# Two layers of gated linear attention, pooled windows and half-step gated FFNs

A Trainium2 kernel in raw Bass, and a series of changes to it. Each change is traced through the code, then its result is given.

The sync engine streams weight pieces into `raw`, the Pool engine splits each into `w_hi` and `w_lo`, and the tensor engine multiplies them with split activations into the four PSUM pairs `PS[0]` to `PS[3]`. Each of the two trips over `l` runs an FFN, a norm, a mixer, a norm, a second FFN and a third norm, with activations kept feature-major in `X`, `x_hi` and `x_lo`. In the mixer four heads share two 128-row tiles each for q and k in `qk`, the even heads on rows 0 to 63 and the odd heads on rows 64 to 127. Scores are formed by a diagonal product and seven levels, gathered by the vector engine in `acc_a` and `acc_t`, and consumed by `attend`. All order between engines comes from semaphores that only count up, with most waits in the layer loop scaled by `l`.

## The inputs

The reference program's inputs, by name, type and shape:

~~~text
x: float32 [1, 512, 1024]
meta_tokens: float32 [16, 1024]
ffn1_w_gate: float32 [2, 1024, 2816]
ffn1_w_up: float32 [2, 1024, 2816]
ffn1_w_down: float32 [2, 2816, 1024]
ln1_g: float32 [2, 1024]
ln1_b: float32 [2, 1024]
w_in: float32 [2, 1024, 2064]
w_gate_up: float32 [2, 16, 256]
b_gate: float32 [2, 256]
w_pool: float32 [2, 4, 128, 128]
pool_scale: float32 [2, 512]
gla_norm_g: float32 [2, 512]
w_out: float32 [2, 1024, 1024]
ln2_g: float32 [2, 1024]
ln2_b: float32 [2, 1024]
ffn2_w_gate: float32 [2, 1024, 2816]
ffn2_w_up: float32 [2, 1024, 2816]
ffn2_w_down: float32 [2, 2816, 1024]
ln3_g: float32 [2, 1024]
ln3_b: float32 [2, 1024]
~~~

## The kernel

This version passes the check below. Parts that the changes do not touch are left out, as marked.

~~~python
from contextlib import ExitStack
import concourse.bass as bass
from concourse import mybir
F32 = mybir.dt.float32
F32R = mybir.dt.float32r
I32 = mybir.dt.int32
ALU = mybir.AluOpType
ACT = mybir.ActivationFunctionType
P = 128
D = 1024
SEQ = 512
DEPTH = 2
META = 16
T = SEQ + META
HALF = T // 2
KC = D // P
FF = 2816
MT = FF // P
PHASES = ((0, 8), (8, 8), (16, 6))
POOL_W = 512
GROUPS = 4
KEY_W = 256
HEADS = 4
DK = 64
DV = 128
RANK = 16
GATE_TEMP = 16.0
WINDOWS = (2, 4, 8, 16)
ALPHA = (2.0 * DEPTH) ** 0.25
LN_EPS = 1e-5
RMS_EPS = 1e-6
SLOTS = 4
RAWS = 2
TILES = 8
PIECE = TILES * P
CH = 128
NCH = SEQ // CH
TAIL = NCH * CH
LEVELS = (64, 32, 16, 8, 4, 2, 1)
FFN_PIECES = 2 * MT + len(PHASES) * KC
MIX_IN = 16
MIX_OUT = 8
LAYER_PIECES = 2 * FFN_PIECES + MIX_IN + MIX_OUT
IN_TILES = (4, 5, 6, 7, 8, 9, 10, 11, 0, 1, 2, 3, 12, 13, 14, 15)
C_LN = 0
C_BG = 48
C_PS = 50
C_GN = 54
C_WP = 64
C_GU = C_WP + GROUPS * P
C_GL = C_GU + KEY_W
C_ALL = C_GL + KC * RANK
STREAM = 36
DVE_MIX = 0
GROUPS_ORDER = ([("q", 0), ("q", 1), ("k", 0), ("k", 1)] + [("v", h) for h in range(4)]
# ... lines 56 to 58 left out
def gate_piece(l, f, m):
    phase = max(p for p, (m0, _) in enumerate(PHASES) if m0 <= m)
    return l * LAYER_PIECES + (f * (FFN_PIECES + MIX_IN + MIX_OUT) + 2 * m + KC * phase + 1)
def down_piece(l, f, p, mo):
    return l * LAYER_PIECES + (f * (FFN_PIECES + MIX_IN + MIX_OUT) + 2 * sum(PHASES[p]) + KC * p + mo + 1)
# ... lines 64 to 74 left out
def build(nc, x_t, stream, params, out_t):
    ctx = ExitStack()
    with ctx:
        def sb(name, shape, dt=F32, where=ctx):
            return where.enter_context(nc.sbuf_tensor(name, shape, dt))
        def sem(name):
            return ctx.enter_context(nc.semaphore(name))
# ... lines 82 to 84 left out
        X = sb("X", [P, KC, T])
# ... lines 86 to 126 left out
        win = sb("win", [P, 2, T])
        v_tok = sb("v_tok", [P, HEADS, NCH, DV])
        v_tail = sb("v_tail", [META, HEADS, DV])
        kd_tok = sb("kd_tok", [P, 2, NCH, CH])
        state = sb("state", [P, 2, NCH, DV])
        s_r = sb("s_r", [P, HEADS, T])
        glr = sb("glr", [RANK, T])
        PS = [ctx.enter_context(nc.psum_tensor(f"PS{i}", [P, 2, 512], F32)) for i in range(4)]
        def pair(i):
            return PS[i][:, :, 0:HALF]
        def halves(ap):
            return ap.rearrange("p (a b) -> p a b", a=2)
        names = """x_loaded par_loaded consts consts_dve masks raw_hi split_done piece_done out_stored setup row_sync
            silu_done prod_done h_hi_done h_lo_done down_evac
            resid_done sq_done s1_done s2_done mean_acc msq_acc mean_sq_done var_done std_done rstd_done mr_done
            xmul_done xhat_done x_hi_done x_full_done x_lo_done init_hi
            pw_acc out_acc qkv_evac u_evac w_evac sr_evac wop_evac glr_acc glr_done z_acc zb_done abs_done en_done
            ln_done b_step b_done arg_step arg_done exp_done qe_done kdec_done ktqt_step ktqt_done lev_acc lev_evac
            diag_acc diag_evac tdiag_acc tdiag_evac vtr_acc v_tok_done v_tail_done ktr_acc kd_tok_done
            u_acc s_step s_done pool_step pool_done wsplit_step o_acc o_done osq_done ms_acc rms_std o_step o_fin
            o_hi_done o_lo_done acc_zero""".split()
        S = {n: sem(n) for n in names}
        raw_full = [sem(f"raw_full{i}") for i in range(RAWS)]
        block = ctx.enter_context(nc.Block())
        LN_PER = 3
        def wait_stream(eng, l, idx):
            name, value = stream_ready(l, idx)
            eng.wait_ge(S[name], value)
        @block.sync
        def _(sp):
            for k in range(KC):
                sp.dma_start(X[:, k, :], x_t[k * P:(k + 1) * P, :]).then_inc(S["x_loaded"], 16)
            for n in range(RAWS):
                sp.dma_start(raw[:, n, :], stream[0, n]).then_inc(raw_full[n], 16)
            with sp.Fori(1, DEPTH * LAYER_PIECES // RAWS) as i:
                for n in range(RAWS):
                    sp.wait_ge(S["split_done"], i * RAWS + (n - RAWS + 1))
                    sp.dma_start(raw[:, n, :], stream[i, n]).then_inc(raw_full[n], 16)
            for k in range(KC):
                sp.wait_ge(S["x_full_done"], DEPTH * LN_PER * KC - KC + k + 1)
                sp.dma_start(out_t[k * P:(k + 1) * P, :], X[:, k, META:T]).then_inc(S["out_stored"], 16)
            sp.wait_ge(S["out_stored"], 16 * KC)
        @block.gpsimd
        def _(pool):
            def split(slot, full, free, done):
                r = slot % RAWS
                pool.wait_ge(S["masks"], 1)
                pool.wait_ge(raw_full[r], full)
                if free is not None:
                    pool.wait_ge(S["piece_done"], free)
                pool.wait_ge(S["split_done"], done)
                nc.gpsimd.tensor_copy(w_hi[:, slot, :], raw[:, r, :]).then_inc(S["raw_hi"], 1)
            def split_rest(slot, done):
                r = slot % RAWS
                pool.wait_ge(S["raw_hi"], done)
                nc.gpsimd.tensor_tensor(w_lo[:, slot, :], raw[:, r, :], w_hi[:, slot, :].bitcast(F32),
                                        ALU.subtract).then_inc(S["split_done"], 1)
            nc.gpsimd.memset(level_mask[:, :, :], 1).then_inc(S["consts"], 1)
            nc.gpsimd.memset(ident_mask[:, :], 0).then_inc(S["consts"], 1)
            nc.gpsimd.memset(ident[:, :], 0.0).then_inc(S["consts"], 1)
            pool.wait_ge(S["consts"], 3)
            n = 3
            for m in (ident_mask, ident):
                nc.gpsimd.affine_select(out=m[:, :], in_=m[:, :], compare_op=ALU.not_equal, fill=1.0, base=0,
                                        pattern=[[-1, P]], channel_multiplier=1).then_inc(S["consts"], 1)
            n += 2
            for i, s in enumerate(LEVELS):
                m = level_mask[:, i, :].rearrange("p (b s) -> p b s", s=s)
                nb = CH // 2 // s
                nc.gpsimd.affine_select(out=m, in_=m, compare_op=ALU.is_ge, fill=0.0, base=0,
                                        pattern=[[-2 * s, nb], [0, s]], channel_multiplier=1).then_inc(S["consts"], 1)
                n += 1
                pool.wait_ge(S["consts"], n)
                nc.gpsimd.affine_select(out=m, in_=m, compare_op=ALU.is_ge, fill=0.0, base=s - 1,
                                        pattern=[[2 * s, nb], [0, s]], channel_multiplier=-1).then_inc(S["consts"], 1)
                n += 1
                pool.wait_ge(S["consts"], n)
            nc.gpsimd.memset(acc_t[:, :, :], 0.0).then_inc(S["masks"], 1)
            for n in range(SLOTS):
                split(n, 16 * (n // RAWS + 1), None, n)
# ... lines 207 to 220 left out
        def _(pe):
            def tile_products(ps, slot, t, k, rhs_hi, rhs_lo, first, last, half):
                hi = w_hi[:, slot, t * P:(t + 1) * P]
                lo = w_lo[:, slot, t * P:(t + 1) * P]
# ... lines 225 to 229 left out
            def product(ps, slot, rhs_hi, rhs_lo, n, t0=0, k0=0):
                for k in range(n):
                    for half in range(2):
                        m = tile_products(ps, slot, t0 + k, k0 + k, rhs_hi, rhs_lo, k == 0, k == n - 1, half)
                return m
            def ffn(l, f):
                F22, FP, FD = l * 44 + 22 * f, l * LAYER_PIECES + f * (FFN_PIECES + MIX_IN + MIX_OUT), \
                    l * 32 + 16 * f
                LN = l * LN_PER + 2 * f
                piece = 0
                for p, (m0, nm) in enumerate(PHASES):
                    last_phase = p == len(PHASES) - 1
                    prev = 16 * 0
                    def gate_up(i, first, base):
                        for j in range(4):
                            m = i * 2 + (m0 + j // 2)
                            pe.wait_ge(S["split_done"], FP + i * 4 + (base + j + 1))
                            if not first:
                                pe.wait_ge(S["silu_done" if j % 2 == 0 else "prod_done"], F22 + m - 1)
                            elif p > 0:
                                pe.wait_ge(S["down_evac"], FD + (8 * (p - 1) + 4 + j + 1))
                            product(j, j, x_hi, x_lo, KC).then_inc(S["piece_done"], 1)
                    if p == 0:
                        for j in range(3):
                            pe.wait_ge(S["split_done"], FP + (j + 1))
                        for k in range(KC):
                            pe.wait_ge(S["x_lo_done"], LN * KC + (k + 1))
                            for j in range(3):
                                for half in range(2):
                                    m = tile_products(j, j, k, k, x_hi, x_lo, k == 0, k == KC - 1, half)
                                if k == KC - 1:
                                    m.then_inc(S["piece_done"], 1)
                        pe.wait_ge(S["split_done"], FP + 4)
                        product(3, 3, x_hi, x_lo, KC).then_inc(S["piece_done"], 1)
                    else:
                        gate_up(0, True, piece)
                    with pe.Fori(1, nm // 2) as i:
                        gate_up(i, False, piece)
                    piece += 2 * nm
                    for mo in range(KC):
                        j = mo % 4
                        pe.wait_ge(S["split_done"], FP + (piece + mo + 1))
                        if mo < 4:
                            pe.wait_ge(S["silu_done" if j % 2 == 0 else "prod_done"],
                                       F22 + (m0 + nm - 1 + mo // 2))
                        elif last_phase:
                            pe.wait_ge(S["resid_done"], LN * KC + (mo - 3))
                        else:
                            pe.wait_ge(S["down_evac"], FD + (8 * p + mo - 3))
                        for k in range(nm):
                            if mo == 0:
                                pe.wait_ge(S["h_lo_done"], F22 + (m0 + k + 1))
                            for half in range(2):
                                m = tile_products(j, (piece + mo) % 4, k, k, h_hi, h_lo, k == 0, k == nm - 1, half)
                        m.then_inc(S["piece_done"], 1)
                    piece += KC
            def ln_stats(LN):
# ... lines 287 to 305 left out
            def mixer(l):
                FP = l * LAYER_PIECES + FFN_PIECES
                LN = l * LN_PER + 1
                for j in range(2):
                    pe.wait_ge(S["split_done"], FP + (j + 1))
                pe.wait_ge(S["par_loaded"], l * 16 + 16)
                for k in range(KC):
                    pe.wait_ge(S["x_lo_done"], LN * KC + (k + 1))
                    for j in range(2):
                        for half in range(2):
                            m = tile_products(j, j, k, k, x_hi, x_lo, k == 0, k == KC - 1, half)
                        if k == KC - 1:
                            m.then_inc(S["piece_done"], 1)
                    for half in range(2):
                        m = nc.tensor.matmul(PS[2][0:RANK, half, 0:HALF], par[:, C_GL + k * RANK:C_GL + (k + 1) * RANK],
# ... lines 321 to 323 left out
                def project(idx):
                    pe.wait_ge(S["split_done"], FP + (pieces[0] + 1))
                    group_free(l, idx - 2)
                    product(idx % 2, pieces[0] % 4, x_hi, x_lo, KC).then_inc(S["piece_done"], 1)
                    pieces[0] += 1
                def pool_product(idx, g):
# ... lines 330 to 333 left out
                                             ft[:, g % 2, half * HALF:(half + 1) * HALF], start=True, stop=True)
                    m.then_inc(S["pw_acc"], 1)
                def gate_logits():
                    pe.wait_ge(S["glr_done"], l + 1)
                    for t in range(2):
                        for half in range(2):
                            m = nc.tensor.matmul(PS[2 + t][:, half, 0:HALF],
                                                 par[0:RANK, C_GU + t * P:C_GU + (t + 1) * P],
                                                 glr[:, half * HALF:(half + 1) * HALF], start=True, stop=True)
                        m.then_inc(S["z_acc"], 1)
                def rows(h):
                    return slice((h % 2) * DK, (h % 2 + 1) * DK)
                def even_tails(product):
                    product(0)
                    product(2).then_inc(S["row_sync"], 1)
                def odd_tails(product):
                    product(1)
                    return product(3)
                def diagonal():
                    pe.wait_ge(S["qkv_evac"], l * 8 + 4)
                    pe.wait_ge(S["zb_done"], l * 2 + 2)
                    for h in range(HEADS):
                        for c in range(NCH):
                            tok = slice(c * CH, (c + 1) * CH)
                            m = nc.tensor.matmul(PS[2 + h % 2][:, h // 2, tok], qk[rows(h), 2 + h // 2, tok],
                                                 qk[rows(h), h // 2, tok], start=True, stop=True)
                    m.then_inc(S["diag_acc"], 1)
                def tail_diagonal(h):
                    return nc.tensor.matmul(PS[3][0:META, 0, place(h) * META:(place(h) + 1) * META],
                                            qk[rows(h), 2 + h // 2, TAIL:T], qk[rows(h), h // 2, TAIL:T],
                                            start=True, stop=True)
                def v_transpose(h):
                    pe.wait_ge(S["qkv_evac"], l * 8 + (4 + h + 1))
                    if h > 0:
                        pe.wait_ge(S["v_tok_done"], l * 4 + h)
                        pe.wait_ge(S["v_tail_done"], l * 4 + h)
                    for c in range(NCH):
                        nc.tensor.transpose(PS[3][:, 1, c * CH:(c + 1) * CH], ft[:, h % 2, c * CH:(c + 1) * CH], ident[:, :])
                    nc.tensor.transpose(PS[3][0:META, 0, 256:256 + DV], ft[:, h % 2, TAIL:T],
                                        ident[:, :]).then_inc(S["vtr_acc"], 1)
                def k_transpose(t):
                    pe.wait_ge(S["kdec_done"], l + 1)
                    if t == 0:
# ... lines 377 to 379 left out
                    for c in range(NCH):
                        m = nc.tensor.transpose(PS[3][:, 1, c * CH:(c + 1) * CH], kdec[:, t, c * CH:(c + 1) * CH], ident[:, :])
                    m.then_inc(S["ktr_acc"], 1)
                def level(i):
                    s = LEVELS[i]
                    if i == 0:
                        pe.wait_ge(S["diag_evac"], l * 2 + 2)
                    else:
                        pe.wait_ge(S["lev_evac"], l * 7 + i)
                    if s <= META // 2:
                        pe.wait_ge(S["v_tail_done"], l * 4 + 4)
                    pe.wait_ge(S["ktqt_done"], l * 7 + (i + 1))
                    tail = s <= META // 2
                    def tail_level(h):
                        return nc.tensor.matmul(PS[3][0:META, 0, place(h) * 8:(place(h) + 1) * 8],
                                                kt[rows(h), i % 2, h // 2, TAIL:T], qt[rows(h), i % 2, h // 2, 256:264],
                                                start=True, stop=True)
                    for h in range(HEADS):
                        if tail and h == 1:
                            even_tails(tail_level)
                        for c in range(NCH):
                            if tail and h == 1 and c == 0:
                                pe.wait_ge(S["row_sync"], l * 5 + (i - 1))
                            m = nc.tensor.matmul(PS[2][:, h % 2, (h // 2) * 256 + c * 64:(h // 2) * 256 + (c + 1) * 64],
                                                 kt[rows(h), i % 2, h // 2, c * CH:(c + 1) * CH],
                                                 qt[rows(h), i % 2, h // 2, c * 64:(c + 1) * 64], start=True, stop=True)
                    if tail:
                        m = odd_tails(tail_level)
                    m.then_inc(S["lev_acc"], 1)
                def chunk_updates(t):
                    pe.wait_ge(S["kd_tok_done"], l * 2 + 2)
                    if t == 1:
                        pe.wait_ge(S["s_done"], l * 2 + 1)
                    pe.wait_ge(S["consts_dve"], 1)
                    for h in (2 * t, 2 * t + 1):
                        for c in range(NCH):
                            m = nc.tensor.matmul(PS[3][rows(h), 1, c * DV:(c + 1) * DV], kd_tok[:, t, c, rows(h)],
                                                 v_tok[:, h, c, :], start=True, stop=True)
                    m.then_inc(S["u_acc"], 1)
                def attend(h):
                    ps = 2 + h % 2
                    if h < 2:
                        pe.wait_ge(S["lev_evac"], l * 7 + 7)
                        pe.wait_ge(S["s_done"], l * 2 + 2)
                    else:
                        pe.wait_ge(S["o_done"], l * 4 + (h - 1))
                    for c in range(NCH):
                        tok = slice(c * CH, (c + 1) * CH)
                        if c > 0:
                            nc.tensor.matmul(PS[ps][:, 0, tok], state[rows(h), h // 2, c - 1, :], qe[rows(h), h // 2, tok],
                                             start=True, stop=False)
                        nc.tensor.matmul(PS[ps][:, 0, tok], v_tok[:, h, c, :], acc_a[:, place(h), c, :], start=c == 0, stop=True)
                    nc.tensor.matmul(PS[ps][:, 1, 0:META], state[rows(h), h // 2, NCH - 1, :], qe[rows(h), h // 2, TAIL:T],
                                     start=True, stop=False)
                    nc.tensor.matmul(PS[ps][:, 1, 0:META], v_tail[:, h, :], acc_t[:, place(h), :], start=False,
                                     stop=True).then_inc(S["o_acc"], 1)
                def rms(h):
                    pe.wait_ge(S["osq_done"], l * 4 + (h + 1))
                    if h < 2:
                        pe.wait_ge(S["o_done"], l * 4 + (h + 3))
                    else:
                        pe.wait_ge(S["rms_std"], l * 4 + (h - 1))
                    for half in range(2):
                        m = nc.tensor.matmul(PS[2 + h % 2][:, half, 0:HALF], ones_rms[:, :],
                                             ex[:, h, half * HALF:(half + 1) * HALF], start=True, stop=True)
                    m.then_inc(S["ms_acc"], 1)
                def out_product(idx, mo, part, rhs_hi, rhs_lo):
                    piece = MIX_IN + part * 4 + mo // 2
                    if mo % 2 == 0:
                        pe.wait_ge(S["split_done"], FP + (piece + 1))
                    group_free(l, idx - 2)
                    m = product(idx % 2, piece % 4, rhs_hi, rhs_lo, 4, 4 * (mo % 2))
                    m.then_inc(S["out_acc" if mo % 2 == 0 else "piece_done"], 1)
                project(2)
                gate_logits()
                project(3)
                project(4)
                diagonal()
                project(5)
                pe.wait_ge(S["masks"], 1)
                pe.wait_ge(S["diag_evac"], l * 2 + 2)
                even_tails(tail_diagonal)
                pe.wait_ge(S["row_sync"], l * 5 + 1)
                v_transpose(0)
                odd_tails(tail_diagonal).then_inc(S["tdiag_acc"], 1)
                project(6)
                level(0)
                v_transpose(1)
                project(7)
                level(1)
                v_transpose(2)
                project(8)
                level(2)
                v_transpose(3)
                project(9)
                pool_product(10, 0)
                level(3)
# ... lines 477 to 503 left out
                for mo in range(8):
                    out_product(28 + mo, mo, 1, x_hi, x_lo)
            pe.wait_ge(S["masks"], 1)
            pe.wait_ge(S["consts_dve"], 1)
            with pe.Fori(0, DEPTH) as l:
                ffn(l, 0)
# ... lines 510 to 515 left out
        def _(act):
            def ffn(l, f):
                F22 = l * 44 + 22 * f
                for m in range(MT):
                    act.wait_ge(S["piece_done"], gate_piece(l, f, m))
                    nc.scalar.activation(halves(silu[:, :]), pair(2 * (m % 2)), ACT.Silu).then_inc(S["silu_done"], 1)
                    act.wait_ge(S["prod_done"], F22 + (m + 1))
                    ph = max(p for p, (m0, _) in enumerate(PHASES) if m0 <= m)
                    nc.scalar.activation(h_hi[:, m - PHASES[ph][0], :], prod[:, :], ACT.Copy).then_inc(S["h_hi_done"], 1)
                squares(l * LN_PER + 2 * f)
            def squares(LN):
                for k in range(KC):
                    act.wait_ge(S["resid_done"], LN * KC + (k + 1))
                    if k >= 2:
                        act.wait_ge(S["s2_done"], LN * 7 + (k - 1 if k > 2 else 1))
                    nc.scalar.activation(sq[:, k % 2, :], X[:, k, :], ACT.Square).then_inc(S["sq_done"], 1)
            def norm(LN, r):
                act.wait_ge(S["mean_acc"], LN + 1)
                nc.scalar.activation(halves(mean_sq[:, :]), pair(0), ACT.Square).then_inc(S["mean_sq_done"], 1)
                act.wait_ge(S["var_done"], LN + 1)
                nc.scalar.activation(mean_sq[:, :], var[:, :], ACT.Sqrt).then_inc(S["std_done"], 1)
                g = C_LN + 16 * r
                for k in range(KC):
                    act.wait_ge(S["xhat_done"], LN * KC + (k + 1))
                    nc.scalar.activation(x_hi[:, k, :], xhat[:, k % 2, :], ACT.Identity, bias=par[:, g + 8 + k:g + 9 + k],
                                         scale=par[:, g + k:g + k + 1]).then_inc(S["x_hi_done"], 1)
                    nc.scalar.activation(X[:, k, :], xhat[:, k % 2, :], ACT.Identity, bias=par[:, g + 8 + k:g + 9 + k],
                                         scale=par[:, g + k:g + k + 1]).then_inc(S["x_full_done"], 1)
            def mixer(l):
                def evac(idx, out, scale=1.0):
                    wait_stream(act, l, idx)
                    nc.scalar.activation(halves(out), pair(idx % 2), ACT.Copy, scale=scale).then_inc(S["qkv_evac"], 1)
                def exp_of(i):
                    act.wait_ge(S["arg_done"], l * 8 + (i + 2))
                    e = ex[:, 2 * (i % 2):2 * (i % 2) + 2, :] if LEVELS[i] <= META // 2 else \
                        ex[:, 2 * (i % 2):2 * (i % 2) + 2, 0:SEQ]
                    nc.scalar.activation(e, e, ACT.Exp, scale=1.0 / GATE_TEMP).then_inc(S["exp_done"], 1)
                def v_to_tokens(h):
                    act.wait_ge(S["vtr_acc"], l * 4 + (h + 1))
                    nc.scalar.activation(v_tok[:, h, :, :].rearrange("p c d -> p (c d)"), PS[3][:, 1, :],
                                         ACT.Copy).then_inc(S["v_tok_done"], 1)
                def k_to_tokens(t):
                    act.wait_ge(S["ktr_acc"], l * 2 + (t + 1))
                    nc.scalar.activation(kd_tok[:, t, :, :].rearrange("p c d -> p (c d)"), PS[3][:, 1, :],
                                         ACT.Copy).then_inc(S["kd_tok_done"], 1)
# ... lines 561 to 597 left out
                for h in range(HEADS):
                    act.wait_ge(S["o_done"], l * 4 + (h + 1))
                    nc.scalar.activation(ex[:, h, :], qk[:, h, :], ACT.Square).then_inc(S["osq_done"], 1)
                for h in range(HEADS):
                    act.wait_ge(S["ms_acc"], l * 4 + (h + 1))
                    nc.scalar.activation(halves(ex[:, h, :]), pair(2 + h % 2), ACT.Sqrt,
                                         bias=rms_eps[:, :]).then_inc(S["rms_std"], 1)
                for h in range(HEADS):
                    act.wait_ge(S["o_fin"], l * 4 + (h + 1))
                    nc.scalar.activation(x_hi[:, h, :], qk[:, h, :], ACT.Copy).then_inc(S["o_hi_done"], 1)
                squares(l * LN_PER + 1)
            act.dma_start(par[:, :], params[0]).then_inc(S["par_loaded"], 16)
            for k in range(KC):
                act.wait_ge(S["x_loaded"], 16 * KC)
                nc.scalar.activation(x_hi[:, k, :], X[:, k, :], ACT.Copy).then_inc(S["init_hi"], 1)
            act.wait_ge(S["consts_dve"], 1)
            act.wait_ge(S["par_loaded"], 16)
            with act.Fori(0, DEPTH) as l:
                ffn(l, 0)
# ... lines 617 to 621 left out
                act.wait_ge(S["x_full_done"], l * 24 + 24)
                act.dma_start(par[:, :], params[l + 1]).then_inc(S["par_loaded"], 16)
                act.wait_ge(S["par_loaded"], l * 16 + 32)
        @block.vector
        def _(dve):
            V = nc.vector
            def ffn(l, f):
                F22 = l * 44 + 22 * f
                down = 0
                FD = l * 48 + 24 * f
                for p, (m0, nm) in enumerate(PHASES):
                    for m in range(m0, m0 + nm):
                        dve.wait_ge(S["silu_done"], F22 + (m + 1))
                        dve.wait_ge(S["piece_done"], gate_piece(l, f, m) + 1)
                        if m > 0:
                            dve.wait_ge(S["h_lo_done"], F22 + m)
                        V.scalar_tensor_tensor(out=halves(prod[:, :]), in0=pair(2 * (m % 2) + 1), scalar=0.5,
                                               in1=halves(silu[:, :]), op0=ALU.mult, op1=ALU.mult).then_inc(S["prod_done"], 1)
                        dve.wait_ge(S["h_hi_done"], F22 + (m + 1))
                        V.tensor_tensor(h_lo[:, m - m0, :], prod[:, :], h_hi[:, m - m0, :].bitcast(F32),
                                        ALU.subtract).then_inc(S["h_lo_done"], 1)
                    if p == len(PHASES) - 1:
                        resid(l * LN_PER + 2 * f, lambda mo: ("piece_done", down_piece(l, f, p, mo)), 4)
                        break
                    for mo in range(KC):
                        dve.wait_ge(S["piece_done"], down_piece(l, f, p, mo))
                        if p == 0:
                            V.scalar_tensor_tensor(out=halves(X[:, mo, :]), in0=halves(X[:, mo, :]), scalar=ALPHA,
                                                   in1=pair(mo % 4), op0=ALU.mult, op1=ALU.add).then_inc(S["down_evac"], 1)
                        else:
                            dve.wait_ge(S["down_evac"], l * 32 + 16 * f + 8)
                            V.tensor_tensor(halves(X[:, mo, :]), halves(X[:, mo, :]), pair(mo % 4),
                                            ALU.add).then_inc(S["down_evac"], 1)
# ... lines 655 to 675 left out
            def norm(LN):
                dve.wait_ge(S["mean_sq_done"], LN + 1)
                dve.wait_ge(S["msq_acc"], LN + 1)
                V.scalar_tensor_tensor(out=halves(var[:, :]), in0=pair(1), scalar=LN_EPS, in1=halves(mean_sq[:, :]),
                                       op0=ALU.add, op1=ALU.subtract).then_inc(S["var_done"], 1)
                dve.wait_ge(S["std_done"], LN + 1)
                V.reciprocal(rstd[:, :], mean_sq[:, :]).then_inc(S["rstd_done"], 1)
                dve.wait_ge(S["rstd_done"], LN + 1)
                V.tensor_tensor(halves(mean_rstd[:, :]), pair(0), halves(rstd[:, :]), ALU.mult).then_inc(S["mr_done"], 1)
                def lo(k):
                    dve.wait_ge(S["x_full_done"], LN * KC + (k + 1))
                    V.tensor_tensor(x_lo[:, k, :], X[:, k, :], x_hi[:, k, :].bitcast(F32),
                                    ALU.subtract).then_inc(S["x_lo_done"], 1)
                for k in range(KC):
                    V.tensor_tensor(xhat[:, k % 2, :], X[:, k, :], rstd[:, :], ALU.mult).then_inc(S["xmul_done"], 1)
                    if k == 0:
                        dve.wait_ge(S["mr_done"], LN + 1)
                    dve.wait_ge(S["xmul_done"], LN * KC + (k + 1))
                    V.tensor_tensor(xhat[:, k % 2, :], xhat[:, k % 2, :], mean_rstd[:, :],
                                    ALU.subtract).then_inc(S["xhat_done"], 1)
                    if k >= 1:
                        lo(k - 1)
                lo(KC - 1)
            def mixer(l):
                pair_exp = [ex[:, 0:2, :], ex[:, 2:4, :]]
                steps = {"pool": 0, "kq": 0, "arg": 0}
                def step(name, total, ins):
                    steps[name] = steps.get(name, 0) + 1
                    ins.then_inc(S[name], 1)
                    dve.wait_ge(S[name], l * total + steps[name])
                dve.wait_ge(S["glr_acc"], l + 1)
                V.tensor_copy(halves(glr[:, :]), PS[2][0:RANK, :, 0:HALF]).then_inc(S["glr_done"], 1)
                V.memset(acc_a[:, :, :, :], 0.0).then_inc(S["acc_zero"], 1)
                dve.wait_ge(S["zb_done"], l * 2 + 2)
                V.scalar_tensor_tensor(out=ex[:, 0:2, :], in0=bcum[:, :, :], scalar=-1.0, in1=bcum[:, :, :],
# ... lines 711 to 719 left out
                def chunks(ap, n=CH, upto=SEQ):
                    return ap[:, :, 0:upto].rearrange("p t (c i) -> p t c i", i=n)
# ... lines 722 to 727 left out
                V.tensor_copy(elast[:, :, :], chunks(pair_exp[0])[:, :, :, CH - 1])
                V.tensor_tensor(qe[:, :, :], qk[:, 0:2, :], pair_exp[0], ALU.mult).then_inc(S["qe_done"], 1)
                dve.wait_ge(S["qe_done"], l + 1)
                def arguments(i):
                    s = LEVELS[i]
                    upto = T if s <= META // 2 else SEQ
                    e = chunks(pair_exp[i % 2], 2 * s, upto)
                    b = chunks(bcum, 2 * s, upto)
                    nb = upto // (2 * s)
                    for t in range(2):
                        ref = b[:, t, :, s - 1:s].to_broadcast([P, nb, s])
                        V.tensor_tensor(e[:, t, :, 0:s], ref, b[:, t, :, 0:s], ALU.subtract).then_inc(S["arg_step"], 1)
                        x = V.tensor_tensor(e[:, t, :, s:2 * s], b[:, t, :, s:2 * s], ref, ALU.subtract)
                        x.then_inc(S["arg_step"] if t == 0 else S["arg_done"], 1)
                def decayed(i):
                    s = LEVELS[i]
                    upto = T if s <= META // 2 else SEQ
                    dve.wait_ge(S["exp_done"], l * 9 + (i + 3))
                    if i >= 2:
                        dve.wait_ge(S["lev_acc"], l * 7 + (i - 1))
                    e = pair_exp[i % 2]
                    V.tensor_tensor(kt[:, i % 2, :, 0:upto], qk[:, 2:4, 0:upto], e[:, :, 0:upto],
                                    ALU.mult).then_inc(S["ktqt_step"], 1)
                    e = chunks(e, 2 * s, upto)
                    q = chunks(qk[:, 0:2, :], 2 * s, upto)
                    o = qt[:, i % 2, :, 0:upto // 2].rearrange("p t (c i) -> p t c i", i=s)
                    V.tensor_tensor(o, q[:, :, :, s:2 * s], e[:, :, :, s:2 * s], ALU.mult).then_inc(S["ktqt_done"], 1)
                    dve.wait_ge(S["ktqt_done"], l * 7 + (i + 1))
                def take_level(i):
                    s = LEVELS[i]
                    nb = CH // 2 // s
                    dve.wait_ge(S["masks"], 1)
                    dve.wait_ge(S["lev_acc"], l * 7 + (i + 1))
                    for hp in range(2):
# ... lines 762 to 777 left out
                def v_tail_copy(h):
                    dve.wait_ge(S["vtr_acc"], l * 4 + (h + 1))
                    V.tensor_copy(v_tail[:, h, :], PS[3][0:META, 0, 256:256 + DV]).then_inc(S["v_tail_done"], 1)
                def pool_windows(g, idx):
                    u = ft[:, g % 2, :]
# ... lines 783 to 796 left out
                    V.tensor_tensor(u[:, 0:w], src[:, 0:w], u[:, 0:w], ALU.subtract).then_inc(S["arg_step"], 1)
                    V.scalar_tensor_tensor(out=u[:, w:T], in0=src[:, w:T], scalar=1.0 / w, in1=u[:, w:T],
                                           op0=ALU.mult, op1=ALU.subtract).then_inc(S["pool_done"], 1)
                    dve.wait_ge(S["pool_done"], l * 4 + (g + 1))
                def pool_out(g, idx):
                    wait_stream(dve, l, idx)
                    ps_scale = par[:, C_PS + g:C_PS + g + 1]
                    V.tensor_scalar(halves(yp_hi[:, g, :]), pair(idx % 2), ps_scale, None, ALU.mult).then_inc(S["wsplit_step"], 1)
                    V.tensor_scalar(halves(win[:, 0, :]), pair(idx % 2), ps_scale, None, ALU.mult).then_inc(S["wsplit_step"], 1)
                    dve.wait_ge(S["wsplit_step"], l * 8 + (2 * g + 2))
                    V.tensor_tensor(yp_lo[:, g, :], win[:, 0, :], yp_hi[:, g, :].bitcast(F32),
                                    ALU.subtract).then_inc(S["w_evac"], 1)
                    dve.wait_ge(S["masks"], 1)
                    dve.wait_ge(S["w_evac"], l * 4 + (g + 1))
                def states(t):
                    dve.wait_ge(S["u_acc"], l * 2 + (t + 1))
                    step("s_step", 6, V.tensor_copy(state[:, t, 0, :], PS[3][:, 1, 0:DV]))
                    for c in range(1, NCH):
                        x = V.scalar_tensor_tensor(out=state[:, t, c, :], in0=state[:, t, c - 1, :],
                                                   scalar=elast[:, t, c:c + 1], in1=PS[3][:, 1, c * DV:(c + 1) * DV],
                                                   op0=ALU.mult, op1=ALU.add)
                        if c < NCH - 1:
                            step("s_step", 6, x)
                    x.then_inc(S["s_done"], 1)
                def take_o(h):
                    dve.wait_ge(S["o_acc"], l * 4 + (h + 1))
                    V.tensor_copy(qk[:, h, 0:SEQ], PS[2 + h % 2][:, 0, :]).then_inc(S["arg_step"], 1)
                    V.tensor_copy(qk[:, h, TAIL:T], PS[2 + h % 2][:, 1, 0:META]).then_inc(S["o_done"], 1)
                def finish_o(h):
                    dve.wait_ge(S["rms_std"], l * 4 + (h + 1))
# ... lines 827 to 830 left out
                def split_o(h):
                    dve.wait_ge(S["o_hi_done"], l * 4 + (h + 1))
                    V.tensor_tensor(x_lo[:, h, :], qk[:, h, :], x_hi[:, h, :].bitcast(F32),
                                    ALU.subtract).then_inc(S["o_lo_done"], 1)
                def take_pool_part(mo):
                    idx = 20 + mo
                    wait_stream(dve, l, idx)
                    V.scalar_tensor_tensor(out=halves(X[:, mo, :]), in0=halves(X[:, mo, :]), scalar=ALPHA,
                                           in1=pair(idx % 2), op0=ALU.mult, op1=ALU.add).then_inc(S["wop_evac"], 1)
                arguments(0)
                dve.wait_ge(S["exp_done"], l * 9 + 2)
                V.tensor_tensor(kdec[:, :, :], qk[:, 2:4, 0:SEQ], ex[:, 2:4, 0:SEQ], ALU.mult).then_inc(S["kdec_done"], 1)
                dve.wait_ge(S["kdec_done"], l + 1)
                arguments(1)
                decayed(0)
                arguments(2)
                dve.wait_ge(S["masks"], 1)
                dve.wait_ge(S["diag_acc"], l + 1)
                for hp in range(2):
                    V.copy_predicated(acc_a[:, 2 * hp:2 * hp + 2, :, :].rearrange("p h c i -> p (h c) i"),
                                      ident_mask[:, :].rearrange("p (o i) -> p o i", o=1).to_broadcast([P, 8, P]),
                                      PS[2 + hp][:, :, :].rearrange("p a (c i) -> p (a c) i", i=CH)).then_inc(S["diag_evac"], 1)
                decayed(1)
                arguments(3)
                dve.wait_ge(S["masks"], 1)
                dve.wait_ge(S["tdiag_acc"], l + 1)
                V.copy_predicated(acc_t[:, :, :], ident_mask[0:META, 0:META].rearrange("p (o i) -> p o i", o=1)
                                  .to_broadcast([META, HEADS, META]),
                                  PS[3][0:META, 0, 0:HEADS * META].rearrange("p (h i) -> p h i", i=META))\
# ... lines 860 to 909 left out
            for ap, val in ((ones_mean[:, :], 1.0 / D), (ones_rms[:, :], 1.0 / DV), (chunk_mask[:, :], 1.0),
                            (ln_eps[:, :], LN_EPS), (rms_eps[:, :], RMS_EPS)):
                i = V.memset(ap, val)
            i.then_inc(S["setup"], 1)
            dve.wait_ge(S["setup"], 1)
            for t in range(META):
                V.memset(inv_count[:, t:t + 1], 1.0 / (t + 1))
            for c in range(1, NCH + 1):
                V.memset(chunk_mask[:, c * CH:c * CH + 1], 0.0)
            V.memset(chunk_mask[:, 0:1], 0.0).then_inc(S["consts_dve"], 1)
            for k in range(KC):
                dve.wait_ge(S["init_hi"], k + 1)
                V.tensor_tensor(x_lo[:, k, :], X[:, k, :], x_hi[:, k, :].bitcast(F32),
                                ALU.subtract).then_inc(S["x_lo_done"], 1)
            dve.wait_ge(S["masks"], 1)
            dve.wait_ge(S["consts_dve"], 1)
            with dve.Fori(0, DEPTH) as l:
                ffn(l, 0)
                norm(l * LN_PER)
                mixer(l)
                norm(l * LN_PER + 1)
                ffn(l, 1)
                norm(l * LN_PER + 2)
def place(h):
    return 2 * (h % 2) + h // 2
def tiles(w):
    k, m = w.shape
    return w.reshape(k // 128, 128, m // 128, 128).transpose(2, 1, 0, 3)
def kernel(x, meta_tokens, ffn1_w_gate, ffn1_w_up, ffn1_w_down, ln1_g, ln1_b, w_in, w_gate_up, b_gate, w_pool,
           pool_scale, gla_norm_g, w_out, ln2_g, ln2_b, ffn2_w_gate, ffn2_w_up, ffn2_w_down, ln3_g, ln3_b):
    import numpy as np
    import concourse.bacc as bacc
    from concourse.bass_utils import run_bass_kernel_spmd
    A = np.asarray
    x_t = np.ascontiguousarray(np.concatenate([A(meta_tokens), A(x)[0]], axis=0).T)
    stream = np.zeros((DEPTH * LAYER_PIECES, P, TILES, P), A(w_in).dtype)
    params = np.zeros((DEPTH + 1, P, C_ALL), A(w_in).dtype)
# ... lines 947 to 979 left out
    aps = [nc.dram_tensor(name, a.shape, F32, kind="ExternalInput").ap() for name, a in arrays.items()]
    out = nc.dram_tensor("out_t", (D, SEQ), F32, kind="ExternalOutput").ap()
# ... lines 982 to 985 left out
~~~

## The check

Each version is built for the chip and then run in the instruction-level simulator with its race detector on. The run must end, and the outputs must be finite and agree with the reference within bounds. A version can fail by a data race (a PSUM bank conflict among them), a semaphore race, a deadlock, NaN or inf, wrong values, a read of memory that it has not written, or a refusal by the build. The simulator fills memory that was never written with NaN and refuses most reads of bytes that still belong to an earlier tile.

## Change 1, to the kernel above

~~~diff
--- before.py
+++ after.py
@@ -343,12 +343,16 @@
                         m.then_inc(S["z_acc"], 1)
                 def rows(h):
                     return slice((h % 2) * DK, (h % 2 + 1) * DK)
-                def even_tails(product):
-                    product(0)
-                    product(2).then_inc(S["row_sync"], 1)
-                def odd_tails(product):
-                    product(1)
-                    return product(3)
+                syncs = [0]
+                def each_head(product):
+                    for h in (0, 2, 1, 3):
+                        m = product(h)
+                        if h == 2:
+                            syncs[0] += 1
+                            m.then_inc(S["row_sync"], 1)
+                            pe.wait_ge(S["masks"], 1)
+                            pe.wait_ge(S["row_sync"], l * 5 + syncs[0])
+                    return m
                 def diagonal():
                     pe.wait_ge(S["qkv_evac"], l * 8 + 4)
                     pe.wait_ge(S["zb_done"], l * 2 + 2)
@@ -358,10 +362,13 @@
                             m = nc.tensor.matmul(PS[2 + h % 2][:, h // 2, tok], qk[rows(h), 2 + h // 2, tok],
                                                  qk[rows(h), h // 2, tok], start=True, stop=True)
                     m.then_inc(S["diag_acc"], 1)
-                def tail_diagonal(h):
-                    return nc.tensor.matmul(PS[3][0:META, 0, place(h) * META:(place(h) + 1) * META],
-                                            qk[rows(h), 2 + h // 2, TAIL:T], qk[rows(h), h // 2, TAIL:T],
-                                            start=True, stop=True)
+                def tail_diagonal():
+                    pe.wait_ge(S["masks"], 1)
+                    pe.wait_ge(S["diag_evac"], l * 2 + 2)
+                    m = each_head(lambda h: nc.tensor.matmul(
+                        PS[3][0:META, 0, place(h) * META:(place(h) + 1) * META], qk[rows(h), 2 + h // 2, TAIL:T],
+                        qk[rows(h), h // 2, TAIL:T], start=True, stop=True))
+                    m.then_inc(S["tdiag_acc"], 1)
                 def v_transpose(h):
                     pe.wait_ge(S["qkv_evac"], l * 8 + (4 + h + 1))
                     if h > 0:
@@ -389,22 +396,15 @@
                     if s <= META // 2:
                         pe.wait_ge(S["v_tail_done"], l * 4 + 4)
                     pe.wait_ge(S["ktqt_done"], l * 7 + (i + 1))
-                    tail = s <= META // 2
-                    def tail_level(h):
-                        return nc.tensor.matmul(PS[3][0:META, 0, place(h) * 8:(place(h) + 1) * 8],
-                                                kt[rows(h), i % 2, h // 2, TAIL:T], qt[rows(h), i % 2, h // 2, 256:264],
-                                                start=True, stop=True)
                     for h in range(HEADS):
-                        if tail and h == 1:
-                            even_tails(tail_level)
                         for c in range(NCH):
-                            if tail and h == 1 and c == 0:
-                                pe.wait_ge(S["row_sync"], l * 5 + (i - 1))
                             m = nc.tensor.matmul(PS[2][:, h % 2, (h // 2) * 256 + c * 64:(h // 2) * 256 + (c + 1) * 64],
                                                  kt[rows(h), i % 2, h // 2, c * CH:(c + 1) * CH],
                                                  qt[rows(h), i % 2, h // 2, c * 64:(c + 1) * 64], start=True, stop=True)
-                    if tail:
-                        m = odd_tails(tail_level)
+                    if s <= META // 2:
+                        m = each_head(lambda h: nc.tensor.matmul(
+                            PS[3][0:META, 0, place(h) * 8:(place(h) + 1) * 8], kt[rows(h), i % 2, h // 2, TAIL:T],
+                            qt[rows(h), i % 2, h // 2, 256:264], start=True, stop=True))
                     m.then_inc(S["lev_acc"], 1)
                 def chunk_updates(t):
                     pe.wait_ge(S["kd_tok_done"], l * 2 + 2)
@@ -456,12 +456,8 @@
                 project(4)
                 diagonal()
                 project(5)
-                pe.wait_ge(S["masks"], 1)
-                pe.wait_ge(S["diag_evac"], l * 2 + 2)
-                even_tails(tail_diagonal)
-                pe.wait_ge(S["row_sync"], l * 5 + 1)
+                tail_diagonal()
                 v_transpose(0)
-                odd_tails(tail_diagonal).then_inc(S["tdiag_acc"], 1)
                 project(6)
                 level(0)
                 v_transpose(1)
@@ -633,8 +629,7 @@
                     for m in range(m0, m0 + nm):
                         dve.wait_ge(S["silu_done"], F22 + (m + 1))
                         dve.wait_ge(S["piece_done"], gate_piece(l, f, m) + 1)
-                        if m > 0:
-                            dve.wait_ge(S["h_lo_done"], F22 + m)
+                        dve.wait_ge(S["h_lo_done"], F22 + m)
                         V.scalar_tensor_tensor(out=halves(prod[:, :]), in0=pair(2 * (m % 2) + 1), scalar=0.5,
                                                in1=halves(silu[:, :]), op0=ALU.mult, op1=ALU.mult).then_inc(S["prod_done"], 1)
                         dve.wait_ge(S["h_hi_done"], F22 + (m + 1))
~~~

The change replaces `even_tails` and `odd_tails` with `each_head`, runs each level's tail products after its main ones and all four tail diagonals before `v_transpose(0)`, and makes the `h_lo_done` wait unconditional. Two things are to be checked: whether each `row_sync` wait separates the even heads' writes from the odd heads' in `PS[3]`, and whether the vector engine's read after `tdiag_acc` stays apart from `v_transpose(0)` writing the same bank.

`syncs[0]` starts at 0 in `mixer`, and `each_head` runs five times a layer: in `tail_diagonal` and at levels 8, 4, 2 and 1. Head 2 raises `row_sync`, and the next `row_sync` wait asks for `l * 5 + syncs[0]`, which runs from 1 to 5 above the layer's base. Matmuls end in program order, so heads 0 and 2 on rows 0 to 63 have written `PS[3]` before heads 1 and 3 on rows 64 to 127 start. The row halves are separated.

In `tail_diagonal` head 3 raises `tdiag_acc`, and `v_transpose(0)` follows. For `h` equal to 0 it waits only for `qkv_evac`, then its last transpose writes `PS[3][0:META, 0, 256:256 + DV]`. The vector engine, released by `tdiag_acc` at `l + 1`, reads `PS[3][0:META, 0, 0:HEADS * META]`.

The columns differ, but `PS[3][:, 0, :]` is 512 fp32 values, one 2 KiB bank, and both use partitions 0 to 15. The Trainium skill's page "PSUM — Partial Sum Buffer" forbids two engines there at once. The transpose does not wait for `tdiag_evac`, nor the read for `vtr_acc`, so they race.

Verdict: it fails with a data race.

Result: the version failed with a data race.

~~~text
PsumBankConflict: PSUM bank conflict (core 0): DVE READ(PS3) and the earlier PE WRITE(PS3) both use PSUM bank 6, partitions 0-31, and nothing orders them: the earlier instruction is PE instruction #3505 and engine DVE is only synchronized with PE instructions through #3500. Two engines may not access one 2048-byte PSUM bank within the same 32-partition quadrant at the same time, reads included and whether or not their bytes overlap (here partitions 0-15 on PE and 0-15 on DVE): the bank is one single-ported RAM per partition and the hardware does not arbitrate. On trn2 the NEFF runs to completion and NRT reports TRAINIUM_NC_ERROR_TYPE_PSUM_COLLISION (NRT_EXEC_COMPLETED_WITH_ERR, code 1004), a colliding read can return corrupted data and a colliding Activation or DVE write is mostly dropped; measured for every pairing of a PE write, an Activation read or write and a DVE read or write in one block, clean across quadrants and across banks. Order the two with a semaphore wait, or put them on different banks. (neuron-cc's scheduler fences such pairs, in a pass concourse does not run; Tile serializes the accesses to each PSUM bank.)
[cut]
~~~

## Change 2, to the kernel above

~~~diff
--- before.py
+++ after.py
@@ -633,8 +633,7 @@
                     for m in range(m0, m0 + nm):
                         dve.wait_ge(S["silu_done"], F22 + (m + 1))
                         dve.wait_ge(S["piece_done"], gate_piece(l, f, m) + 1)
-                        if m > 0:
-                            dve.wait_ge(S["h_lo_done"], F22 + m)
+                        dve.wait_ge(S["h_lo_done"], F22 + m)
                         V.scalar_tensor_tensor(out=halves(prod[:, :]), in0=pair(2 * (m % 2) + 1), scalar=0.5,
                                                in1=halves(silu[:, :]), op0=ALU.mult, op1=ALU.mult).then_inc(S["prod_done"], 1)
                         dve.wait_ge(S["h_hi_done"], F22 + (m + 1))
@@ -806,7 +805,6 @@
                     dve.wait_ge(S["wsplit_step"], l * 8 + (2 * g + 2))
                     V.tensor_tensor(yp_lo[:, g, :], win[:, 0, :], yp_hi[:, g, :].bitcast(F32),
                                     ALU.subtract).then_inc(S["w_evac"], 1)
-                    dve.wait_ge(S["masks"], 1)
                     dve.wait_ge(S["w_evac"], l * 4 + (g + 1))
                 def states(t):
                     dve.wait_ge(S["u_acc"], l * 2 + (t + 1))
@@ -844,7 +842,6 @@
                 arguments(1)
                 decayed(0)
                 arguments(2)
-                dve.wait_ge(S["masks"], 1)
                 dve.wait_ge(S["diag_acc"], l + 1)
                 for hp in range(2):
                     V.copy_predicated(acc_a[:, 2 * hp:2 * hp + 2, :, :].rearrange("p h c i -> p (h c) i"),
~~~

The change makes the `h_lo_done` wait in the vector engine's `ffn` unconditional and removes two of that engine's `masks` waits, in `pool_out` and before the `diag_acc` wait. Two things are to be checked: whether the `h_lo_done` count awaited at `m` equal to 0 is always already reached, and whether the remaining `masks` waits order every later read of `ident_mask` after its writes.

`h_lo_done` rises once per `m`, on the vector engine's subtraction into `h_lo`, so 22 times per `ffn` and 44 times per layer. With `F22 = l * 44 + 22 * f`, the four calls await 0, 22, 44 and 66 at `m` equal to 0. The semaphore starts at 0, and the 22 increments of each earlier call stand ahead in this engine's own program. None of them depends on the call that is waiting, so the count is always reached.

`ident_mask` is written by one `memset` and one `affine_select` on the Pool engine, both counted in `consts`. That count is 3 memsets, 2 identity selects and 14 level selects, 19 in all. The last level step waits for 19 before Pool issues the `acc_t` memset that raises `masks`, so `masks` at 1 means that both writes have finished.

The vector engine still runs `dve.wait_ge(S["masks"], 1)` before `with dve.Fori(0, DEPTH) as l:`. The `copy_predicated` into `acc_a` comes after that wait in the same stream, in both layers, and no printed line writes `ident_mask` again.

Verdict: it passes the check.

Result: the version passed the check.

## Change 3, on top of change 2

~~~diff
--- before.py
+++ after.py
@@ -389,22 +389,15 @@
                     if s <= META // 2:
                         pe.wait_ge(S["v_tail_done"], l * 4 + 4)
                     pe.wait_ge(S["ktqt_done"], l * 7 + (i + 1))
-                    tail = s <= META // 2
-                    def tail_level(h):
-                        return nc.tensor.matmul(PS[3][0:META, 0, place(h) * 8:(place(h) + 1) * 8],
-                                                kt[rows(h), i % 2, h // 2, TAIL:T], qt[rows(h), i % 2, h // 2, 256:264],
-                                                start=True, stop=True)
                     for h in range(HEADS):
-                        if tail and h == 1:
-                            even_tails(tail_level)
                         for c in range(NCH):
-                            if tail and h == 1 and c == 0:
-                                pe.wait_ge(S["row_sync"], l * 5 + (i - 1))
-                            m = nc.tensor.matmul(PS[2][:, h % 2, (h // 2) * 256 + c * 64:(h // 2) * 256 + (c + 1) * 64],
+                            m = nc.tensor.matmul(PS[2][:, h // 2, (h % 2) * 256 + c * 64:(h % 2) * 256 + (c + 1) * 64],
                                                  kt[rows(h), i % 2, h // 2, c * CH:(c + 1) * CH],
                                                  qt[rows(h), i % 2, h // 2, c * 64:(c + 1) * 64], start=True, stop=True)
-                    if tail:
-                        m = odd_tails(tail_level)
+                    if s <= META // 2:
+                        for h in range(HEADS):
+                            m = nc.tensor.matmul(PS[3][0:META, 0, h * 8:(h + 1) * 8], kt[rows(h), i % 2, h // 2, TAIL:T],
+                                                 qt[rows(h), i % 2, h // 2, 256:264], start=True, stop=True)
                     m.then_inc(S["lev_acc"], 1)
                 def chunk_updates(t):
                     pe.wait_ge(S["kd_tok_done"], l * 2 + 2)
@@ -428,10 +421,10 @@
                         if c > 0:
                             nc.tensor.matmul(PS[ps][:, 0, tok], state[rows(h), h // 2, c - 1, :], qe[rows(h), h // 2, tok],
                                              start=True, stop=False)
-                        nc.tensor.matmul(PS[ps][:, 0, tok], v_tok[:, h, c, :], acc_a[:, place(h), c, :], start=c == 0, stop=True)
+                        nc.tensor.matmul(PS[ps][:, 0, tok], v_tok[:, h, c, :], acc_a[:, h, c, :], start=c == 0, stop=True)
                     nc.tensor.matmul(PS[ps][:, 1, 0:META], state[rows(h), h // 2, NCH - 1, :], qe[rows(h), h // 2, TAIL:T],
                                      start=True, stop=False)
-                    nc.tensor.matmul(PS[ps][:, 1, 0:META], v_tail[:, h, :], acc_t[:, place(h), :], start=False,
+                    nc.tensor.matmul(PS[ps][:, 1, 0:META], v_tail[:, h, :], acc_t[:, h, :], start=False,
                                      stop=True).then_inc(S["o_acc"], 1)
                 def rms(h):
                     pe.wait_ge(S["osq_done"], l * 4 + (h + 1))
@@ -805,6 +798,7 @@
                     dve.wait_ge(S["wsplit_step"], l * 8 + (2 * g + 2))
                     V.tensor_tensor(yp_lo[:, g, :], win[:, 0, :], yp_hi[:, g, :].bitcast(F32),
                                     ALU.subtract).then_inc(S["w_evac"], 1)
+                    dve.wait_ge(S["masks"], 1)
                     dve.wait_ge(S["w_evac"], l * 4 + (g + 1))
                 def states(t):
                     dve.wait_ge(S["u_acc"], l * 2 + (t + 1))
@@ -842,6 +836,7 @@
                 arguments(1)
                 decayed(0)
                 arguments(2)
+                dve.wait_ge(S["masks"], 1)
                 dve.wait_ge(S["diag_acc"], l + 1)
                 for hp in range(2):
                     V.copy_predicated(acc_a[:, 2 * hp:2 * hp + 2, :, :].rearrange("p h c i -> p (h c) i"),
~~~

The change regroups `level`'s outputs in `PS[2]` and `PS[3]` by plain head index, drops its `row_sync` steps, indexes `acc_a` and `acc_t` by `h` in `attend`, and restores two `masks` waits. Two things are to be checked: whether `diagonal`, `tail_diagonal` and `level` fill the slots in `attend`'s head order, and whether matmuls on different row halves never write one PSUM bank together.

`diagonal` still writes `PS[2 + h % 2][:, h // 2, tok]`, and the `copy_predicated` loop moves `PS[2 + hp]` into slots `2 * hp` and `2 * hp + 1`. Head `h` therefore lands in slot `place(h)`: heads 0, 1, 2, 3 in slots 0, 2, 1, 3. `tail_diagonal` also uses `place(h)`. `level` now lays heads out as 0, 1, 2, 3, and `attend` reads slot `h`. The diagonal parts of heads 1 and 2 are exchanged, a wrong value, but `attend` waits for all seven `lev_evac` counts, so `level(0)` comes first.

In `level(0)` the target is `PS[2][:, h // 2, (h % 2) * 256 + ...]`. Head 0 with `c` equal to 3 writes columns 192 to 255 of half 0 from rows 0 to 63. The next matmul, head 1 with `c` equal to 0, writes columns 256 to 319 of the same half from rows 64 to 127.

Half 0 is one bank, and both cover all 128 partitions. The Trainium skill's page "PSUM — Partial Sum Buffer" says that different row tiles may not write one bank together. `level` has no wait inside its head loop, so these two writes race.

Verdict: it fails with a data race.

Result: the version failed with a data race.

~~~text
PsumBankConflict: PSUM bank conflict (core 0): PE WRITE(PS2) and the earlier PE WRITE(PS2) both use PSUM bank 4, partitions 0-31, and nothing orders them: the earlier instruction is PE instruction #3557 and engine PE is only synchronized with PE instructions through #3498. PSUM collision: two Tensor Engine matmuls from different row tiles (stationary operands at SBUF partitions 0 and 64, tiling mode 64x128) write the same PSUM bank quadrant (partitions 0-127 and 0-127) without ordering. The PE array runs different row tiles of one tiling mode concurrently; on trn2 this is NRT error 1004 (PSUM_COLLISION) at 4 or more fp32 columns per matmul and silently wrong sums at 1-2 columns. Order the two with a semaphore wait, or put them on different banks. (neuron-cc's scheduler fences such pairs, in a pass concourse does not run; Tile serializes the accesses to each PSUM bank.)
[cut]
~~~

## Change 4, on top of change 2

~~~diff
--- before.py
+++ after.py
@@ -136,7 +136,7 @@
             return PS[i][:, :, 0:HALF]
         def halves(ap):
             return ap.rearrange("p (a b) -> p a b", a=2)
-        names = """x_loaded par_loaded consts consts_dve masks raw_hi split_done piece_done out_stored setup row_sync
+        names = """x_loaded par_loaded consts consts_dve masks raw_hi split_done piece_done out_stored setup
             silu_done prod_done h_hi_done h_lo_done down_evac
             resid_done sq_done s1_done s2_done mean_acc msq_acc mean_sq_done var_done std_done rstd_done mr_done
             xmul_done xhat_done x_hi_done x_full_done x_lo_done init_hi
@@ -355,13 +355,16 @@
                     for h in range(HEADS):
                         for c in range(NCH):
                             tok = slice(c * CH, (c + 1) * CH)
-                            m = nc.tensor.matmul(PS[2 + h % 2][:, h // 2, tok], qk[rows(h), 2 + h // 2, tok],
+                            m = nc.tensor.matmul(PS[2 + h // 2][:, h % 2, tok], qk[rows(h), 2 + h // 2, tok],
                                                  qk[rows(h), h // 2, tok], start=True, stop=True)
                     m.then_inc(S["diag_acc"], 1)
-                def tail_diagonal(h):
-                    return nc.tensor.matmul(PS[3][0:META, 0, place(h) * META:(place(h) + 1) * META],
-                                            qk[rows(h), 2 + h // 2, TAIL:T], qk[rows(h), h // 2, TAIL:T],
-                                            start=True, stop=True)
+                def tail_diagonal():
+                    pe.wait_ge(S["masks"], 1)
+                    pe.wait_ge(S["diag_evac"], l * 2 + 2)
+                    for h in range(HEADS):
+                        m = nc.tensor.matmul(PS[3][0:META, 0, h * META:(h + 1) * META], qk[rows(h), 2 + h // 2, TAIL:T],
+                                             qk[rows(h), h // 2, TAIL:T], start=True, stop=True)
+                    m.then_inc(S["tdiag_acc"], 1)
                 def v_transpose(h):
                     pe.wait_ge(S["qkv_evac"], l * 8 + (4 + h + 1))
                     if h > 0:
@@ -389,22 +392,15 @@
                     if s <= META // 2:
                         pe.wait_ge(S["v_tail_done"], l * 4 + 4)
                     pe.wait_ge(S["ktqt_done"], l * 7 + (i + 1))
-                    tail = s <= META // 2
-                    def tail_level(h):
-                        return nc.tensor.matmul(PS[3][0:META, 0, place(h) * 8:(place(h) + 1) * 8],
-                                                kt[rows(h), i % 2, h // 2, TAIL:T], qt[rows(h), i % 2, h // 2, 256:264],
-                                                start=True, stop=True)
                     for h in range(HEADS):
-                        if tail and h == 1:
-                            even_tails(tail_level)
                         for c in range(NCH):
-                            if tail and h == 1 and c == 0:
-                                pe.wait_ge(S["row_sync"], l * 5 + (i - 1))
-                            m = nc.tensor.matmul(PS[2][:, h % 2, (h // 2) * 256 + c * 64:(h // 2) * 256 + (c + 1) * 64],
+                            m = nc.tensor.matmul(PS[2][:, h // 2, (h % 2) * 256 + c * 64:(h % 2) * 256 + (c + 1) * 64],
                                                  kt[rows(h), i % 2, h // 2, c * CH:(c + 1) * CH],
                                                  qt[rows(h), i % 2, h // 2, c * 64:(c + 1) * 64], start=True, stop=True)
-                    if tail:
-                        m = odd_tails(tail_level)
+                    if s <= META // 2:
+                        for h in range(HEADS):
+                            m = nc.tensor.matmul(PS[3][0:META, 0, h * 8:(h + 1) * 8], kt[rows(h), i % 2, h // 2, TAIL:T],
+                                                 qt[rows(h), i % 2, h // 2, 256:264], start=True, stop=True)
                     m.then_inc(S["lev_acc"], 1)
                 def chunk_updates(t):
                     pe.wait_ge(S["kd_tok_done"], l * 2 + 2)
@@ -428,10 +424,10 @@
                         if c > 0:
                             nc.tensor.matmul(PS[ps][:, 0, tok], state[rows(h), h // 2, c - 1, :], qe[rows(h), h // 2, tok],
                                              start=True, stop=False)
-                        nc.tensor.matmul(PS[ps][:, 0, tok], v_tok[:, h, c, :], acc_a[:, place(h), c, :], start=c == 0, stop=True)
+                        nc.tensor.matmul(PS[ps][:, 0, tok], v_tok[:, h, c, :], acc_a[:, h, c, :], start=c == 0, stop=True)
                     nc.tensor.matmul(PS[ps][:, 1, 0:META], state[rows(h), h // 2, NCH - 1, :], qe[rows(h), h // 2, TAIL:T],
                                      start=True, stop=False)
-                    nc.tensor.matmul(PS[ps][:, 1, 0:META], v_tail[:, h, :], acc_t[:, place(h), :], start=False,
+                    nc.tensor.matmul(PS[ps][:, 1, 0:META], v_tail[:, h, :], acc_t[:, h, :], start=False,
                                      stop=True).then_inc(S["o_acc"], 1)
                 def rms(h):
                     pe.wait_ge(S["osq_done"], l * 4 + (h + 1))
@@ -456,12 +452,8 @@
                 project(4)
                 diagonal()
                 project(5)
-                pe.wait_ge(S["masks"], 1)
-                pe.wait_ge(S["diag_evac"], l * 2 + 2)
-                even_tails(tail_diagonal)
-                pe.wait_ge(S["row_sync"], l * 5 + 1)
+                tail_diagonal()
                 v_transpose(0)
-                odd_tails(tail_diagonal).then_inc(S["tdiag_acc"], 1)
                 project(6)
                 level(0)
                 v_transpose(1)
@@ -805,6 +797,7 @@
                     dve.wait_ge(S["wsplit_step"], l * 8 + (2 * g + 2))
                     V.tensor_tensor(yp_lo[:, g, :], win[:, 0, :], yp_hi[:, g, :].bitcast(F32),
                                     ALU.subtract).then_inc(S["w_evac"], 1)
+                    dve.wait_ge(S["masks"], 1)
                     dve.wait_ge(S["w_evac"], l * 4 + (g + 1))
                 def states(t):
                     dve.wait_ge(S["u_acc"], l * 2 + (t + 1))
@@ -842,6 +835,7 @@
                 arguments(1)
                 decayed(0)
                 arguments(2)
+                dve.wait_ge(S["masks"], 1)
                 dve.wait_ge(S["diag_acc"], l + 1)
                 for hp in range(2):
                     V.copy_predicated(acc_a[:, 2 * hp:2 * hp + 2, :, :].rearrange("p h c i -> p (h c) i"),
@@ -927,8 +921,6 @@
                 norm(l * LN_PER + 1)
                 ffn(l, 1)
                 norm(l * LN_PER + 2)
-def place(h):
-    return 2 * (h % 2) + h // 2
 def tiles(w):
     k, m = w.shape
     return w.reshape(k // 128, 128, m // 128, 128).transpose(2, 1, 0, 3)
~~~

The change removes `place` and `row_sync`, stores heads in plain order from `diagonal` through `attend`, issues each set of tail products in one loop, and restores two `masks` waits. Two things are to be checked: whether every writer and reader of `acc_a` and `acc_t` uses the same head order, and whether even and odd heads' matmuls on different row halves never write one PSUM bank together.

`diagonal` now writes `PS[2 + h // 2][:, h % 2, tok]`, and the `copy_predicated` loop carries `PS[2 + hp]` to slots `2 * hp` and `2 * hp + 1`, so head `h` lands in slot `h`. `tail_diagonal` uses columns from `h * META`, `level` blocks 0 to 3 in head order, and `attend` slot `h`. The printed head order agrees.

The four heads of `diagonal` fall in four different banks. In `tail_diagonal` all four target `PS[3][0:META, 0, ...]`, one bank, partitions 0 to 15. Head 0 reads rows 0 to 63 and writes columns 0 to 15; head 1 reads rows 64 to 127 and writes columns 16 to 31 directly after. The waits for `masks` and `diag_evac` precede the loop, and none stands between heads.

By the Trainium skill's page "PSUM — Partial Sum Buffer", software must keep different row tiles from writing one bank at once. Heads 0 and 1 race here. `v_transpose(0)` later writes this bank while the vector engine may read it after `tdiag_acc`, and `level(0)` pairs heads 0 and 1 in one half of `PS[2]`, but `tail_diagonal` is issued before both.

Verdict: it fails with a data race.

Result: the version failed with a data race.

~~~text
PsumBankConflict: PSUM bank conflict (core 0): PE WRITE(PS3) and the earlier PE WRITE(PS3) both use PSUM bank 6, partitions 0-31, and nothing orders them: the earlier instruction is PE instruction #3497 and engine PE is only synchronized with PE instructions through #3448. PSUM collision: two Tensor Engine matmuls from different row tiles (stationary operands at SBUF partitions 0 and 64, tiling mode 64x32) write the same PSUM bank quadrant (partitions 0-15 and 0-15) without ordering. The PE array runs different row tiles of one tiling mode concurrently; on trn2 this is NRT error 1004 (PSUM_COLLISION) at 4 or more fp32 columns per matmul and silently wrong sums at 1-2 columns. Order the two with a semaphore wait, or put them on different banks. (neuron-cc's scheduler fences such pairs, in a pass concourse does not run; Tile serializes the accesses to each PSUM bank.)
[cut]
~~~
